# A change to a kernel

A Trainium2 kernel in raw Bass. Each change is traced through the code before it is run; then its result is given, and at the end why.

## The inputs

From the reference program:

~~~python
D_MODEL = 1024
BATCH = 1
SEQ = 512
DEPTH = 1
SB_HEADS = 8
SB_HEAD_DIM = 64
SB_WIDTH = SB_HEADS * SB_HEAD_DIM
SB_BLOCK = 128
GLA_HEADS = 4
GLA_DK = 64
GLA_DV = 128
GLA_KW = GLA_HEADS * GLA_DK
GLA_VW = GLA_HEADS * GLA_DV
GLA_RANK = 16
GLA_TAU = 16.0
GLA_CHUNK = 64
D_FF = 2816
CONV_WIDTH = 3
EPS = 1e-6
IN_SIZES = (SB_WIDTH, SB_WIDTH, SB_WIDTH,
            GLA_KW, GLA_KW, GLA_VW, GLA_VW,
            GLA_RANK,
            D_MODEL, D_MODEL)
IN_TOTAL = sum(IN_SIZES)
DEPTH_2 = 2
GRID_W = 64
POOL_WINDOWS = (2, 4, 8, 16)
N_POOL_GROUPS = 4
POOL_GROUP_DIM = D_MODEL // 8
POOL_DIM = N_POOL_GROUPS * POOL_GROUP_DIM
ATT_HEADS = 8
ATT_KV_HEADS = 2
ATT_HEAD_DIM = D_MODEL // 16
ATT_Q_DIM = ATT_HEADS * ATT_HEAD_DIM
ATT_KV_DIM = ATT_KV_HEADS * ATT_HEAD_DIM
Q_BLOCK = 128
ROPE_THETA = 10000.0
EVEN_IN_DIM = POOL_DIM + ATT_Q_DIM + 2 * ATT_KV_DIM
EVEN_MIX_DIM = POOL_DIM + ATT_Q_DIM
MLSTM_HEADS = 8
MLSTM_QK_DIM = D_MODEL // 16
N_GATES = 4 * MLSTM_HEADS
def setup_inputs(seed=0):
    out = dict(first_inputs(seed))
    for name, value in second_inputs(seed + 1).items():
        if name != "x":
            out[name + "_2"] = value
    return out
def setup_inputs(seed=0):
    import zlib
    import numpy as np
    out = dict(_drawn_inputs(seed))
    spreads = {}
    factors = {'norm_mix_g': 2.862,
     'b_gate': 8.0,
     'b_alpha': 3.321,
     'gla_norm_g': 7.572,
     'norm_ffn_g': 3.556,
     'conv_b': 8.0,
     'ev_b_pool_2': 5.955,
     'ev_q_gain_2': 8.0,
     'ev_k_gain_2': 8.0,
     'od_conv_b_2': 24.249}
    for name, (base, spread) in spreads.items():
        noise = np.random.default_rng([zlib.crc32(name.encode()), seed]).standard_normal(out[name].shape)
        drawn = base * np.exp(spread * noise) if base else spread * noise
        out[name] = __import__('jax').numpy.asarray(drawn.astype(out[name].dtype))
    for name, factor in factors.items():
        out[name] = (out[name] * factor).astype(out[name].dtype)
    return out
~~~

## The kernel

This version passes the check below. Parts that the changes do not touch are left out, as marked.

~~~python
from contextlib import ExitStack
import math
import numpy as np
import concourse.bass as bass
from concourse import mybir
F = mybir.dt.float32
R = mybir.dt.float32r
ALU = mybir.AluOpType
ACT = mybir.ActivationFunctionType
AX_X = mybir.AxisListType.X
P = 128
T = 512
TB = T // P
D = 1024
KT = D // P
FF = 2816
HALF = FF // P // 2
# ... lines 18 to 20 left out
SB_H, SB_D = 8, 64
# ... lines 22 to 53 left out
C0, KIND, COUNT = {}, {}, {}
_c = 0
for _name, _k, _cnt in STAGES:
    C0[_name], KIND[_name], COUNT[_name] = _c, _k, _cnt
# ... lines 58 to 67 left out
def build(nc, xT, w2048, w1024, w1408, ada, c_d, par_d, cst_d, gla_d, rope_d, pool_d, outT):
    with ExitStack() as ctx:
        def sb(name, shape, dt=F):
            return ctx.enter_context(nc.sbuf_tensor(name, shape, dt))
        def sem(name):
            return ctx.enter_context(nc.semaphore(name))
        h = sb("h", [P, KT, T])
        xh, xl = sb("xh", [P, KT, T], R), sb("xl", [P, KT, T], R)
        raw = sb("raw", [P, 2, 2048])
        wh, wl = sb("wh", [P, 2, 2048], R), sb("wl", [P, 2, 2048], R)
        zh, zl = sb("zh", [P, HALF, T], R), sb("zl", [P, HALF, T], R)
# ... lines 79 to 85 left out
        arena = sb("arena", [P, 32, T])
        pairs = ctx.enter_context(nc.psum_tensor("pairs", [P, 4, T], F))
        aux = ctx.enter_context(nc.psum_tensor("aux", [P, 4, T], F))
        def pc(name, i=0, n=1):
            return par[:, PAR_COLS[name][0] + i:PAR_COLS[name][0] + i + n]
# ... lines 91 to 94 left out
        raw_full = [sem("raw_full0"), sem("raw_full1")]
        hi_done, lo_done = sem("hi_done"), sem("lo_done")
        mm_done = sem("mm_done")
        drained = sem("drained")
        consts, par_in = sem("consts"), sem("par_in")
        x_in = [sem(f"x_in{i}") for i in range(4)]
# ... lines 101 to 106 stand in the diff
            c0 = C0[stage]
            c, end = c0 + lo, c0 + (COUNT[stage] if hi is None else hi)
            while c < end and c < 2:
                body(c, c % 2, c - c0)
                c += 1
            pairs_n = (end - c) // 2
            if pairs_n > 1:
                with eng.Fori(0, pairs_n) as i:
                    body(i * 2 + c, c % 2, i * 2 + (c - c0))
                    body(i * 2 + (c + 1), (c + 1) % 2, i * 2 + (c + 1 - c0))
            elif pairs_n == 1:
                body(c, c % 2, c - c0)
                body(c + 1, (c + 1) % 2, c + 1 - c0)
            c += 2 * pairs_n
            if c < end:
                body(c, c % 2, c - c0)
# ... lines 123 to 125 left out
        def s(name):
            if name not in S:
                S[name] = sem(name)
            return S[name]
# ... lines 130 to 132 left out
        NORM_TO = {"n_mix": "sb_q", "n_ffn": "up0", "n_final": "pool_u", "n_e2": "e_up0", "n_o1": "ml_qk",
                   "n_o2": "o_up0"}
        NORM_OF_STAGE = {stage: name for name, stage in NORM_AFTER.items() if stage}
# ... lines 136 to 138 left out
        sq_zero, zeroed = s("sq_zero"), s("zeroed")
        sq_done, sq_acc = s("sq_done"), s("sq_acc")
        sq_sum = s("sq_sum")
        rstd_done = s("rstd_done")
        u_hi, u_ready, u_free = s("u_hi"), s("u_ready"), s("u_free")
# ... lines 144 to 148 left out
        SQ_ACC = arena[:, 26, :]
        GQ_SQ = [arena[:, 8, :], arena[:, 9, :]]
        GQ_ACC = arena[:, 15, :]
        RSTD = arena[:, 30, :]
# ... lines 153 to 171 left out
        def tile_act(a, name, k, slot):
            n = NORM_OF[name]
            if not (is_static(k) and k < 2):
                a.wait_ge(sq_acc, k + (KT * n - 1))
            elif n:
                a.wait_ge(sq_sum, n)
            tile = h[:, bass.ds(k, 1), :].rearrange("p a t -> p (a t)")
            a.activation(SQ[slot], tile, ACT.Square).then_inc(sq_done, 1)
            if name == "n_final":
                if not (is_static(k) and k < 2):
                    a.wait_ge(gq_acc, k - 1)
                else:
                    a.wait_ge(gsc_done, 1)
                a.activation(GQ_SQ[slot], tile, ACT.Square, scale=pc_at("norm_final", k)).then_inc(gq_done, 1)
            elif name == "n_o1" and is_static(k) and k < 2:
                a.wait_ge(mod_done, 4)
            a.activation(u_of(name)[0][:, bass.ds(k, 1), :].rearrange("p a t -> p (a t)"), tile, ACT.Copy,
                         scale=gain_at(name, k)).then_inc(u_hi, 1)
        def square_zero(v, name):
            n = NORM_OF[name]
            if n:
                v.wait_ge(sq_sum, n)
            v.memset(SQ_ACC, 0.0).then_inc(sq_zero, 1)
            v.wait_ge(sq_zero, n + 1)
        def tile_dve(v, name, k, slot):
            n = NORM_OF[name]
            v.wait_ge(sq_done, k + (KT * n + 1))
            if not (is_static(k) and k < 1):
                v.wait_ge(sq_acc, k + KT * n)
            v.tensor_tensor(SQ_ACC, SQ_ACC, SQ[slot], ALU.add).then_inc(sq_acc, 1)
            if name == "n_final":
                v.wait_ge(gq_done, k + 1)
                if not (is_static(k) and k < 1):
                    v.wait_ge(gq_acc, k)
                v.tensor_tensor(GQ_ACC, GQ_ACC, GQ_SQ[slot], ALU.add).then_inc(gq_acc, 1)
            v.wait_ge(u_hi, k + (KT * n + 1))
# ... lines 208 to 251 stand in the diff
            if name == "n_final":
                a.activation(RBOTH, LNV, ACT.Exp, scale=-1.0).then_inc(f_r1, 1)
                a.activation(RSTD, LNV, ACT.Exp, scale=-0.5).then_inc(f_r1, 1)
                a.wait_ge(f_step, 2)
                a.activation(LN2, LN2, ACT.Ln, scale=1.0 / D, bias=pc("eps")).then_inc(f_step, 1)
                a.wait_ge(f_step, 4)
                a.activation(RSTD_PS, LN2, ACT.Exp, scale=-0.5).then_inc(s("norm_ln"), 1)
                a.activation(RBOTH, LN2, ACT.Exp, scale=-0.5).then_inc(rstd_done, 1)
            else:
                a.activation(RSTD_PS, LNV, ACT.Exp, scale=-0.5).then_inc(s("norm_ln"), 1)
                a.activation(RSTD, LNV, ACT.Exp, scale=-0.5).then_inc(rstd_done, 1)
            c0 = C0[NORM_TO[name]]
            if NORM_TO[name] in ADA_OF:
                ada_first(a, NORM_TO[name])
            for k in range(KT):
                a.wait_ge(xn_done, KT * n + k + 1)
                if name in SHIFTED:
                    if k < KT - 1:
                        a.wait_ge(u_free, (KT - 1) * SHIFTED[name] + k + 1)
                    else:
                        a.wait_ge(mm_done, c0 + 1)
                    a.activation(xh[:, k, :], XN[:, k % 2, :], ACT.Identity, bias=shift_at(name, k)).then_inc(xh_done, 1)
                else:
                    a.activation(xh[:, k, :], XN[:, k % 2, :], ACT.Copy).then_inc(xh_done, 1)
                if k == 2 and name in SHIFTED:
# ... lines 277 to 283 stand in the diff
            n = NORM_OF[name]
            p.wait_ge(ones_in, 16)
            if n:
                p.wait_ge(rstd_done, n)
            p.wait_ge(sq_acc, KT * (n + 1))
            p.matmul(aux[:, 0, :], cm("ones"), SQ_ACC, start=True, stop=True).then_inc(sq_sum, 1)
            if name == "n_final":
                p.wait_ge(gq_acc, KT)
                p.matmul(aux[:, 2, :], cm("ones"), GQ_ACC, start=True, stop=True).then_inc(f_step, 1)
        def shift_pe(p, name, slot):
            p.wait_ge(sh_lo, SHIFTED[name] + 1)
            for k in range(KT):
                for w in (wh, wl):
                    mm = p.matmul(aux[0:2, 1, 0:256], shs[:, k, :], w[:, slot, k * 256:(k + 1) * 256],
                                  start=(k == 0 and w is wh), stop=(k == KT - 1 and w is wl),
                                  skip_group_check=True)
            mm.then_inc(sh_mm, 1)
        def shift_sum_pe(p, name):
            p.wait_ge(sh_row, SHIFTED[name] + 1)
            for m in range(2):
# ... lines 304 to 321 stand in the diff
                    p.matmul(pairs[:, 2 * slot + m, :], wh[:, slot, at:at + P], uh[:, k, :], start=(k == 0), stop=False)
                    p.matmul(pairs[:, 2 * slot + m, :], wl[:, slot, at:at + P], uh[:, k, :], start=False, stop=False)
                    mm = p.matmul(pairs[:, 2 * slot + m, :], wh[:, slot, at:at + P], ul[:, k, :], start=False,
                                  stop=(k == KT - 1))
                if k < KT - 1:
                    if name in SHIFTED:
# ... lines 328 to 334 stand in the diff
            if name in SHIFTED:
                shift_sum_pe(p, name)
        def renorm_dve(v, name):
            n, c = NORM_OF[name], C0[NORM_TO[name]]
            slot = c % 2
            both = pairs[:, 2 * slot:2 * slot + 2, :]
# ... lines 341 to 350 stand in the diff
                v.tensor_tensor(both, both, rstd, ALU.mult).then_inc(rn_step, 1)
                v.wait_ge(sh_mm, 2 * q + 2)
                v.tensor_copy(wsh[:, :], aux[:, 1, 256:258]).then_inc(sh_sum, 1)
                v.wait_ge(rn_step, q + 1)
                v.wait_ge(sh_sum, q + 1)
                if name == "n_final":
                    for m in range(2):
                        ins = v.tensor_scalar(UP[:, m, PAD:PAD + T], pairs[:, 2 * slot + m, :], wsh[:, m:m + 1], None,
                                              ALU.add)
                        if m == 0:
                            ins.then_inc(renormed, 1)
                    ins.then_inc(drained, 1)
                    return
                for m in range(2):
# ... lines 365 to 370 stand in the diff
                v.wait_ge(sh_hi, SHIFTED[name] + 1)
                v.tensor_tensor(shs[:, :, 1], shift_at(name, 0, KT), shs[:, :, 0].bitcast(F), ALU.subtract
                                ).then_inc(sh_lo, 1)
            if name == "n_final":
                v.wait_ge(f_r1, 1)
                v.wait_ge(f_step, 1)
                v.tensor_tensor(LN2, aux[:, 2, :], RBOTH, ALU.mult).then_inc(f_step, 1)
# ... lines 378 to 383 stand in the diff
                        v.wait_ge(x_ready, KT * n + k - 1)
                    v.scalar_tensor_tensor(XN[:, k % 2, :], h[:, k, :], gain_at(name, k), RSTD_PS, ALU.mult, ALU.mult
                                           ).then_inc(xn_done, 1)
                if k:
                    v.wait_ge(xh_done, KT * n + k)
                    src, dst = XN[:, (k - 1) % 2, :], xl[:, k - 1, :]
                    hi = xh[:, k - 1, :].bitcast(F)
                    if name in SHIFTED:
                        v.scalar_tensor_tensor(dst, src, shift_at(name, k - 1), hi, ALU.add, ALU.subtract
# ... lines 393 to 400 stand in the diff
            if not (is_static(c) and c < 2):
                a.wait_ge(mm_done, c - 1)
            a.activation(wh[:, slot, :], raw[:, slot, :], ACT.Copy).then_inc(hi_done, 1)
        def linear_pe(p, stage, ready=None, norm=None, lo=0, hi=None, mid=None):
# ... lines 405 to 418 stand in the diff
                            at = k * 256 + m * P
                            mm = p.matmul(pairs[:, 2 * slot + m, :], w[:, slot, at:at + P], (xh, xl)[part][:, k, :],
                                          start=(k == 0 and w is wh and part == 0), stop=(k == KT - 1 and part == 1))
                mm.then_inc(mm_done, 1)
# ... lines 423 to 429 stand in the diff
                    p.wait_ge(hid_done, l + (UP_N[stage] * HALF - 1))
                else:
                    p.wait_ge(drained, c - 1)
                src = (zh, zl) if stage in ("att_out", "ml_out") else (xh, xl)
                if kind in ("F", "KV"):
                    for m in range(2 if kind == "F" else 1):
# ... lines 436 to 445 left out
                if kind in ("T", "KV"):
                    n = 256 if kind == "T" else P
                    for tb in range(TB):
# ... lines 449 to 454 left out
                        for k in range(KT):
                            if in_halves and tb == 0 and k == KT // 2:
                                p.wait_ge(lo_done, c + 1)
# ... lines 458 to 462 left out
                if kind in ("S", "B", "D"):
                    src = (xh, xl) if kind == "S" else (zh, zl)
                    tiles = {"S": [range(KT)], "B": [range(4), range(4, 8)], "D": [range(HALF)]}[kind]
                    for m, ks in enumerate(tiles):
                        for k in ks:
                            for w, part in passes:
                                mm = p.matmul(pairs[:, 2 * slot + m, :], w[:, slot, k * P:(k + 1) * P],
                                              src[part][:, k, :],
                                              start=(k == ks[0] and w is wh and part == 0),
                                              stop=(k == ks[-1] and part == 1))
# ... lines 473 to 479 stand in the diff
                halves = stage in HALF_OF
                src = (zh, zl) if kind in ("B", "D") or stage in ("att_out", "ml_out") else (xh, xl)
                tiles = {"F": [range(KT)] * 2, "B": [range(4), range(4, 8)], "D": [range(HALF)]}[kind]
                for m, ks in enumerate(tiles):
                    for k in ks:
                        if m == 0 or kind == "B":
                            p.wait_ge(*ready(k))
                        if stage == "out" and m == 0 and k == KT // 2:
                            p.wait_ge(lo_done, c + 1)
                        at = k * 256 + m * P if kind == "F" else k * P
                        for w, part in passes:
                            mm = p.matmul(pairs[:, 2 * slot + m, :], w[:, slot, at:at + P], src[part][:, k, :],
                                          start=(k == ks[0] and w is wh and part == 0),
                                          stop=(k == ks[-1] and part == 1))
# ... lines 494 to 500 stand in the diff
            elif stage in UP_N:
                chunk_loop(p, stage, body, hi=2)
                chunk_loop(p, stage, body, lo=2)
            elif ready:
                chunk_loop(p, stage, first_z, hi=1)
                chunk_loop(p, stage, body, lo=1)
            else:
                chunk_loop(p, stage, body, lo=lo, hi=hi)
        def hi_only(a, stage):
            last = 1 if end_of(stage) == N_CHUNKS else 0
            norm = NORM_OF_STAGE.get(stage)
            lo = 1 if KIND[stage] == "D" else 0
            def body(c, slot, l):
                if not (KIND[stage] == "D" and is_static(l) and l == 0):
                    hi_part(a, c + 1, 1 - slot)
                if norm and KIND[stage] == "D":
                    if is_static(l) and l == 0:
                        return
                    a.wait_ge(drained, c)
                    tile_act(a, norm, l - 1, 1 - slot)
                elif norm:
                    a.wait_ge(res_half, l + (HALF_OF[stage] + 1))
                    tile_act(a, norm, l * 2, 0)
                    a.wait_ge(drained, c + 1)
                    tile_act(a, norm, l * 2 + 1, 1)
            if norm:
                chunk_loop(a, stage, body, hi=3)
                chunk_loop(a, stage, body, lo=3, hi=COUNT[stage] - last)
                if KIND[stage] == "D":
                    a.wait_ge(drained, end_of(stage))
                    tile_act(a, norm, KT - 1, (end_of(stage) - 1) % 2)
            else:
                chunk_loop(a, stage, body, lo=lo, hi=COUNT[stage] - last)
        def drain_copy(v, stage, dst, scale=1.0, lo=0):
            def body(c, slot, l):
                v.wait_ge(mm_done, c + 1)
                src = pairs[:, 2 * slot:2 * slot + 2, :]
                if KIND[stage] == "T":
                    src = src.rearrange("p b (t n) -> p (b t) n", n=256)
                v.tensor_scalar(dst(l), src, scale, None, ALU.mult).then_inc(drained, 1)
            chunk_loop(v, stage, body, lo=lo)
        def drain_residual(v, stage, gate=None):
            norm = NORM_OF_STAGE.get(stage)
            def add(l, ps):
# ... lines 545 to 548 left out
            def body(c, slot, l, before=True):
                if KIND[stage] == "D":
                    v.wait_ge(mm_done, c + 1)
                    add(l, pairs[:, 2 * slot:2 * slot + 1, :]).then_inc(drained, 1)
# ... lines 553 to 556 left out
                else:
                    v.wait_ge(mm_half, l + (HALF_OF[stage] + 1))
                    add(l * 2, pairs[:, 2 * slot:2 * slot + 1, :]).then_inc(res_half, 1)
                    if before:
                        tile_dve(v, norm, l * 2 - 1, 1)
                    v.wait_ge(mm_done, c + 1)
                    add(l * 2 + 1, pairs[:, 2 * slot + 1:2 * slot + 2, :]).then_inc(drained, 1)
# ... lines 564 to 587 left out
        def up_open_act(a, stage):
            slot = C0[stage] % 2
            a.wait_ge(renormed, NORM_OF[NORM_INTO[stage]])
            if stage == "up0":
                a.activation(apad[slot][:, 2:T + 2], pairs[:, 2 * slot, :], ACT.Copy).then_inc(a_copied, 1)
            else:
                a.activation(ACTV[:, slot, :], pairs[:, 2 * slot, :], ACT.Silu).then_inc(act_done, 1)
# ... lines 595 to 597 left out
        def up_act(a, stage):
# ... lines 599 to 602 left out
            def body(c, slot, l, ahead=True, open_=True):
                f = l + n0
                if open_:
                    a.wait_ge(mm_done, c + 1)
                if first:
                    if open_:
                        a.activation(apad[slot][:, 2:T + 2], pairs[:, 2 * slot, :], ACT.Copy).then_inc(a_copied, 1)
# ... lines 610 to 613 left out
                else:
                    if open_:
                        a.activation(ACTV[:, slot, :], pairs[:, 2 * slot, :], ACT.Silu).then_inc(act_done, 1)
# ... lines 617 to 620 left out
                a.activation(zh[:, bass.ds(l, 1), :], HID[:, slot:slot + 1, :], ACT.Copy).then_inc(hid_hi, 1)
# ... lines 622 to 632 left out
        def up_dve(v, stage):
# ... lines 634 to 636 left out
            def body(c, slot, l):
                f = l + n0
                if first:
                    v.wait_ge(a_copied, f + 1)
                    w = lambda tap: pc_at("conv_w", l + (tap * 22 + half))
                    v.tensor_scalar(CONV[:, slot, :], apad[slot][:, 0:T], w(0), pc_at("conv_b", l + half),
                                    ALU.mult, ALU.add).then_inc(conv_step, 1)
                    v.wait_ge(conv_step, f * 2 + 1)
                    v.scalar_tensor_tensor(CONV[:, slot, :], apad[slot][:, 1:T + 1], w(1), CONV[:, slot, :],
                                           ALU.mult, ALU.add).then_inc(conv_step, 1)
                    v.wait_ge(conv_step, f * 2 + 2)
                    v.scalar_tensor_tensor(CONV[:, slot, :], apad[slot][:, 2:T + 2], w(2), CONV[:, slot, :],
                                           ALU.mult, ALU.add).then_inc(conv_done, 1)
# ... lines 650 to 653 left out
                v.tensor_tensor(zl[:, bass.ds(l, 1), :], HID[:, slot:slot + 1, :],
                                zh[:, bass.ds(l, 1), :].bitcast(F), ALU.subtract).then_inc(drained, 1)
# ... lines 656 to 671 left out
        def ada_load(sp, stage, slot, l):
            for i in range(ADA_OF[stage][1]):
                A, at = ada_at(stage, slot, l, i)
                if not (is_static(A) and A < ADA_SLOTS):
                    sp.wait_ge(ada_done, A - (ADA_SLOTS - 1))
                sp.dma_start(ada_raw[:, at, :], ada[bass.ds(A, 1), :, :].rearrange("a p n -> p (a n)")
                             ).then_inc(ada_full[at], 16)
        def ada_dve(v, stage, slot, l):
            for i in range(ADA_OF[stage][1]):
                A, at = ada_at(stage, slot, l, i)
                v.wait_ge(ada_full[at], A * 4 + (16 - 4 * at))
                v.scalar_tensor_tensor(ada_raw[:, at, :], ada_raw[:, at, :], 1.0, cond_row[:, :], ALU.mult, ALU.mult,
                                       accum_out=mod_raw[:, bass.ds(A, 1)]).then_inc(ada_done, 1)
# ... lines 685 to 692 left out
        SBQ, SBK = arena[:, 0:4, :], arena[:, 4:8, :]
# ... lines 694 to 1058 left out
        def gla_act(a):
# ... lines 1060 to 1078 left out
            def hi(l):
# ... lines 1080 to 1112 left out
        def gla_dve(v):
# ... lines 1114 to 1135 left out
            def scaled(j):
                for hd in (2 * j, 2 * j + 1):
                    v.wait_ge(g_rs, hd + 1)
                    if j:
                        v.wait_ge(z_lo, 4 + hd - 1)
                    t = G_T[:, hd % 2, :]
                    v.scalar_tensor_tensor(t, aux[:, hd % 2, :], pc("gla_g", hd), G_RS[:, hd % 2, :], ALU.mult, ALU.mult
                                           ).then_inc(g_t1, 1)
                    v.wait_ge(g_t1, hd + 1)
                    v.tensor_tensor(t, t, GR[hd], ALU.mult).then_inc(g_t2, 1)
                for hd in (2 * j, 2 * j + 1):
                    v.wait_ge(z_hi, 4 + hd + 1)
                    v.tensor_tensor(zl[:, 4 + hd, :], G_T[:, hd % 2, :], zh[:, 4 + hd, :].bitcast(F), ALU.subtract
                                    ).then_inc(z_lo, 1)
# ... lines 1150 to 1238 left out
        def pool_u_dve(v, l):
# ... lines 1240 to 1247 left out
            for g in (2 * l, 2 * l + 1):
                done = sum(i + 2 for i in range(g))
# ... lines 1250 to 1385 left out
        def kv_pe(p, m, k0=0, k1=KT):
            slot = C_KV % 2
            if m == 0 and k0 == 0:
                p.wait_ge(lo_done, C_KV + 1)
# ... lines 1390 to 1395 left out
            if k1 == KT:
                mm.then_inc(mm_done if m else kv_half, 1)
# ... lines 1398 to 1478 left out
        def front_act(a):
# ... lines 1480 to 1492 left out
            a.wait_ge(mm_done, C_KV + 1)
            a.activation(A_VT, V_BANK, ACT.Copy).then_inc(drained, C_KV + 1 - C_Q)
            a.wait_ge(v_turned, 1)
            a.activation(AV, V_TURN.rearrange("p (b n) -> p b n", n=P), ACT.Copy).then_inc(v_copied, 1)
        def att_act(a):
# ... lines 1498 to 1505 left out
            def copy_t(n):
# ... lines 1507 to 1511 left out
                a.activation(APT[n // 2 % 2][:, :, (n % 2) * P:(n % 2 + 1) * P],
                             aux[:, 0:2, :].rearrange("p j (s t) -> p (j s) t", t=P), ACT.Copy).then_inc(e_tc, 1)
            def out_hi(pr):
                a.wait_ge(valued, 2 * (pr + 1))
                a.activation(zh[:, 4 + pr, :], aux[:, 2 + pr % 2, :], ACT.Copy).then_inc(z_hi, 1)
# ... lines 1517 to 1545 left out
        def att_dve(v):
# ... lines 1547 to 1557 left out
            for n in range(AN):
# ... lines 1559 to 1566 left out
                ins.then_inc(e_pn, 1)
                if n == 0:
                    pool_lo_dve(v, 2)
                    pool_lo_dve(v, 3)
# ... lines 1571 to 1577 stand in the diff
        flat = arena[:, :, :].rearrange("p a b -> p (a b)")
        MVX = flat[:, 0:TB * ML_H * 129].rearrange("p (b h n) -> p b h n", b=TB, n=129)
        MQK = arena[:, 9:17, :]
        CPAD = [arena[:, 17 + 2 * i:19 + 2 * i, :].rearrange("p a b -> p (a b)")[:, 0:T + 4] for i in range(4)]
        CO = aux[:, 0:4, :]
        m_conv, m_silu = sem("m_conv"), sem("m_silu")
        def conv5_dve(v):
# ... lines 1585 to 1589 left out
            def body(c, slot, l):
                if is_static(l) and l == 0:
                    v.wait_ge(renormed, NORM_OF["n_o1"])
                v.wait_ge(mm_done, c + 1)
# ... lines 1594 to 1598 left out
                for m in range(2):
# ... lines 1600 to 1605 left out
                    for tap in range(1, 5):
# ... lines 1607 to 1612 left out
                        v.scalar_tensor_tensor(out, src0, w(tap), src1, ALU.mult, ALU.add).then_inc(m_conv, 1)
# ... lines 1614 to 1631 left out
        def v_drain(v, l):
# ... lines 1633 to 1636 left out
            v.wait_ge(mm_done, c + 1)
# ... lines 1638 to 1641 left out
        def rows_dve(v):
            b = pairs[:, 2 * (C_G % 2), :]
            r40 = lambda n: rows[n][0:GROW, :]
            v.wait_ge(mm_done, C_G + 1)
            v.tensor_scalar(r40("gi"), b[0:GROW, :], pc("gate_b", 0)[0:GROW], None, ALU.add).then_inc(m_gate, 1)
            v.tensor_scalar(r40("gf"), b[64:64 + GROW, :], pc("gate_b", 1)[64:64 + GROW], -1.0,
                            ALU.add, ALU.mult).then_inc(drained, 1)
# ... lines 1649 to 1653 left out
        def scans_dve(v):
# ... lines 1655 to 1666 left out
            v.tensor_tensor(r40("u"), r40("gi"), r40("sum"), ALU.add).then_inc(m_row, 1)
# ... lines 1668 to 1672 left out
            v.tensor_tensor(r40("m"), r40("mx"), r40("sum"), ALU.subtract).then_inc(m_row, 1)
# ... lines 1674 to 1685 left out
        def em_act(a):
            a.wait_ge(m_row, M_ROW["floor"])
            a.activation(rows["m"][0:GROW, :], rows["m"][0:GROW, :], ACT.Exp, scale=-1.0).then_inc(m_em, 1)
# ... lines 1689 to 1716 left out
        def ml_load_out(sp):
            sp.wait_ge(m_row, M_ROW["neg"])
            for d in range(2):
                sp.dma_start(mx_rows[:, d, :], rows["mx"][32 * d:32 * d + ML_H, :]).then_inc(mx_out, 16)
            sp.wait_ge(mx_out, 32)
        def ml_load(sp, first, last):
            for hf in range(first, last):
                pr, half = hf // 2, hf % 2
                if hf >= 2:
                    sp.wait_ge(k_ar, 2 * (hf - 1))
                for j in range(2):
                    sp.dma_start(arena[:, 24 + 2 * (hf % 2) + j, :].rearrange("p (d t) -> p d t", d=2),
                                 mx_rows[2 * pr + j:2 * pr + j + 1, :, half * 2 * P:(half + 1) * 2 * P]
                                 .to_broadcast([P, 2, 2 * P])).then_inc(mx_full[hf % 2], 16)
# ... lines 1731 to 1799 left out
        def ml_act(a):
# ... lines 1801 to 1805 left out
            for n in range(MN + 2):
# ... lines 1807 to 1816 left out
                if n >= 2:
# ... lines 1818 to 1823 left out
                    a.activation(M_RS[q % 2], M_MS[q % 2], ACT.Ln, scale=1.0 / P, bias=pc("eps")).then_inc(k_ln, 1)
                    a.wait_ge(k_ln, q + 1)
                    a.activation(M_RS[q % 2], M_RS[q % 2], ACT.Exp, scale=-0.5).then_inc(k_rs, 1)
# ... lines 1827 to 1838 left out
        def ml_dve(v):
# ... lines 1840 to 1845 left out
            for n in range(1, MN + 2):
                if n < MN:
                    ml_weighted_dve(v, n)
                if n >= 2:
                    q = n - 2
                    v.wait_ge(k_t1, q + 1)
                    for j in range(2):
                        t = MH[q % 3][:, j, :]
                        v.scalar_tensor_tensor(t, pv_bank(q)[:, j, 129:129 + P], M_RC[q % 3][:, j, 1:2], t,
                                               ALU.mult, ALU.add).then_inc(k_hs, 1)
# ... lines 1856 to 1872 left out
        def ml_o_act(a):
            def body(c, slot, l):
                hi_part(a, c + 1, 1 - slot)
                a.wait_ge(mm_done, c + 1)
# ... lines 1877 to 1880 left out
                a.activation(zh[:, bass.ds(l * 2, 2), :], OV[:, 2 * slot:2 * slot + 2, :], ACT.Copy).then_inc(z_hi, 1)
            chunk_loop(a, "ml_o", body)
        def ml_o_dve(v):
            def body(c, slot, l):
# ... lines 1885 to 1891 left out
                v.tensor_tensor(zl[:, bass.ds(l * 2, 2), :], OV[:, 2 * slot:2 * slot + 2, :],
                                zh[:, bass.ds(l * 2, 2), :].bitcast(F), ALU.subtract).then_inc(drained, 1)
# ... lines 1894 to 1899 left out
        def _(sp):
            sp.dma_start(par[:, :], par_d).then_inc(par_in, 16)
            def x_load(i):
                sp.dma_start(h[:, 2 * i:2 * i + 2, :], xT[:, 2 * i * T:(2 * i + 2) * T]
                             .rearrange("p (k t) -> p k t", t=T)).then_inc(x_in[i], 16)
            x_load(0)
            for stage, kind, _ in STAGES:
                w = WIDTH[kind]
                if stage == "g_q":
                    sp.wait_ge(drained, end_of("sb_q"))
                    sp.dma_start(G_CST[:, 0:GLA_W], gla_d).then_inc(gla_in, 16)
                def body(c, slot, l):
# ... lines 1912 to 1926 stand in the diff
                    sp.dma_start(raw[:, slot, 0:w], streams[w][bass.ds(l + ROW0[stage], 1), :, :]
                                 .rearrange("a p n -> p (a n)")).then_inc(raw_full[slot], 16)
                if stage == "ml_o":
                    ml_load_out(sp)
                    ml_load(sp, 0, 2)
                    chunk_loop(sp, stage, body, hi=2)
                    ml_load(sp, 2, MN // 2)
# ... lines 1934 to 1936 left out
                else:
                    chunk_loop(sp, stage, body, hi=2)
                    if stage == "out":
                        sp.wait_ge(drained, end_of("branch"))
                    else:
                        sp.wait_ge(z_lo, 16)
# ... lines 1943 to 1945 left out
            for k in range(KT):
                sp.wait_ge(drained, C0["o_down1"] + k + 1)
                sp.dma_start(outT[:, k * T:(k + 1) * T], h[:, k, :]).then_inc(stored, 16)
            sp.wait_ge(stored, 16 * KT)
        @block.gpsimd
        def _(g):
            for stage, kind, _ in STAGES:
                w = WIDTH[kind]
                def body(c, slot, l):
# ... lines 1955 to 1961 stand in the diff
                        g.tensor_tensor(wl[:, 1, HW:2 * HW], raw[:, 1, HW:2 * HW], wh[:, 1, HW:2 * HW].bitcast(F),
                                        ALU.subtract).then_inc(lo_done, 1)
                        return
                    g.wait_ge(hi_done, c + 1)
                    g.tensor_tensor(wl[:, slot, 0:w], raw[:, slot, 0:w], wh[:, slot, 0:w].bitcast(F), ALU.subtract
                                    ).then_inc(lo_done, 1)
                def body_halves(c, slot, l):
                    g.wait_ge(hi_done, c + 1)
                    for at, done in ((0, half_lo), (HW, lo_done)):
                        g.tensor_tensor(wl[:, slot, at:at + HW], raw[:, slot, at:at + HW],
                                        wh[:, slot, at:at + HW].bitcast(F), ALU.subtract).then_inc(done, 1)
# ... lines 1973 to 1975 left out
                elif stage == "ml_o":
                    ml_gpsimd(g)
                    chunk_loop(g, stage, body)
                else:
                    chunk_loop(g, stage, body)
        @block.scalar
        def _(a):
            first_act(a)
# ... lines 1984 to 1990 stand in the diff
            hi_only(a, "out")
            norm_act(a, "n_ffn", mid=lambda: up_open_act(a, "up0"))
            for i in range(2):
                up_act(a, f"up{i}")
                hi_only(a, f"down{i}")
# ... lines 1996 to 2019 left out
            hi_only(a, "ml_out")
            norm_act(a, "n_o2", mid=lambda: up_open_act(a, "o_up0"))
            for i in range(2):
                up_act(a, f"o_up{i}")
                hi_only(a, f"o_down{i}")
        @block.vector
# ... lines 2026 to 2032 stand in the diff
            branch_dve(v)
            v.wait_ge(cond_done, 1)
            drain_residual(v, "out")
# ... lines 2036 to 2040 left out
            for i in range(2):
                up_dve(v, f"up{i}")
                if i == 1:
                    mod_dve(v, 0)
                    v.wait_ge(mod_done, 2)
                    v.tensor_tensor(gsc[:, :], pc("norm_final", 0, KT), mod[:, 0, 8:16], ALU.mult).then_inc(gsc_done, 1)
# ... lines 2047 to 2075 left out
            drain_residual(v, "ml_out", gate_col(1, 16))
            norm_dve(v, "n_o2")
            for i in range(2):
                up_dve(v, f"o_up{i}")
# ... lines 2080 to 2087 stand in the diff
            linear_pe(p, "out", lambda k: (drained, C0["branch"] + k + 1))
            for i in range(2):
                linear_pe(p, f"up{i}", norm="n_ffn" if i == 0 else None)
                linear_pe(p, f"down{i}", lambda k: (drained, C0[f"up{i}"] + k + 1))
            front_pe(p)
            att_pe(p)
            linear_pe(p, "att_out", lambda k: (z_lo, 8 + k + 1))
            for i in range(2):
                linear_pe(p, f"e_up{i}", norm="n_e2" if i == 0 else None)
                linear_pe(p, f"e_down{i}", lambda k: (drained, C0[f"e_up{i}"] + k + 1))
# ... lines 2098 to 2111 left out
            linear_pe(p, "ml_out", lambda k: (drained, C0["ml_o"] + k // 2 + 1))
            for i in range(2):
                linear_pe(p, f"o_up{i}", norm="n_o2" if i == 0 else None)
                linear_pe(p, f"o_down{i}", lambda k: (drained, C0[f"o_up{i}"] + k + 1))
# ... lines 2116 to 2140 left out
def pool_reciprocals():
    t = np.arange(T)
    rows = []
    for w in (2, 4, 8, 16):
        lo, hi = np.clip(t - w // 2, 0, T), np.clip(t + w - w // 2, 0, T)
# ... lines 2146 to 2150 left out
    at = np.cumsum([0, 512, 512, 512, 256, 256, 512, 512, 16, 1024, 1024])
# ... lines 2152 to 2224 left out
~~~

## The check

Each version is built for the chip and then run in the instruction-level simulator with its race detector on. The run must end, and the outputs must be finite and agree with the reference within bounds. A version can fail by a data race, a semaphore race, a deadlock, NaN or inf, wrong values, a read of memory that it has not written, or a refusal by the build. The simulator fills memory that was never written with NaN and refuses most reads of bytes that still belong to an earlier tile.

## Change 1, to the kernel above

~~~diff
--- before.py
+++ after.py
@@ -101,6 +101,7 @@
         ones_in = sem("ones_in")
         half_in = [sem("half_in0"), sem("half_in1")]
         half_hi, half_lo = sem("half_hi"), sem("half_lo")
+        quarter_in = sem("quarter_in")
         HW = 1024
         stored = sem("stored")
         def chunk_loop(eng, stage, body, lo=0, hi=None):
@@ -208,44 +209,63 @@
             uh, ul = u_of(name)
             v.scalar_tensor_tensor(ul[:, bass.ds(k, 1), :], h[:, bass.ds(k, 1), :], gain_at(name, k),
                                    uh[:, bass.ds(k, 1), :].bitcast(F), ALU.mult, ALU.subtract).then_inc(u_ready, 1)
+        FSQ = [aux[:, 2, :], aux[:, 3, :]]
+        QW = HW // 2
         def first_act(a):
+            def scaled(k):
+                a.wait_ge(x_in[k // 2], 16)
+                a.activation(zh[:, k, :], h[:, k, :], ACT.Copy, scale=pc("norm_mix", k)).then_inc(u_hi, 1)
+            for at, to, done in ((0, QW, half_in[0]), (QW, HW, quarter_in), (HW, 2 * HW, raw_full[0])):
+                a.dma_start(raw[:, 0, at:to], w2048[0:1, :, at:to].rearrange("a p n -> p (a n)")).then_inc(done, 16)
+            a.preload_act_table_set("natural_log_exp_and_others")
             a.wait_ge(par_in, 16)
+            for i in range(2):
+                a.wait_ge((half_in[0], quarter_in)[i], 16)
+                a.activation(wh[:, 0, i * QW:(i + 1) * QW], raw[:, 0, i * QW:(i + 1) * QW], ACT.Copy).then_inc(half_hi, 1)
+                scaled(i)
+            other_half(a, 0)
+            for k in range(2, KT):
+                scaled(k)
+            a.wait_ge(half_in[1], 16)
+            a.activation(wh[:, 1, 0:HW], raw[:, 1, 0:HW], ACT.Copy).then_inc(half_hi, 1)
+            other_half(a, 1)
             for k in range(KT):
-                a.wait_ge(x_in[k // 2], 16)
-                tile_act(a, "n_mix", k, k % 2)
-                if k == 0:
-                    first_half(a, 0)
-                if k == 1:
-                    other_half(a, 0)
-            first_half(a, 1)
-            other_half(a, 1)
-        def first_half(a, c):
-            a.wait_ge(half_in[c], 16)
-            a.activation(wh[:, c, 0:HW], raw[:, c, 0:HW], ACT.Copy).then_inc(half_hi, 1)
+                if k >= 2:
+                    a.wait_ge(sq_acc, k - 1)
+                a.activation(FSQ[k % 2], h[:, k, :], ACT.Square).then_inc(sq_done, 1)
         def other_half(a, c):
             a.wait_ge(raw_full[c], 16)
             a.activation(wh[:, c, HW:2 * HW], raw[:, c, HW:2 * HW], ACT.Copy).then_inc(hi_done, 1)
         def first_dve(v):
+            v.memset(WARM, 0.0)
+            square_zero(v, "n_mix")
             v.wait_ge(par_in, 16)
-            square_zero(v, "n_mix")
             for k in range(KT):
-                tile_dve(v, "n_mix", k, k % 2)
-                if k == 0:
-                    v.wait_ge(half_hi, 1)
-                    v.tensor_tensor(wl[:, 0, 0:HW], raw[:, 0, 0:HW], wh[:, 0, 0:HW].bitcast(F), ALU.subtract
+                if k < 2:
+                    at = slice(k * QW, (k + 1) * QW)
+                    v.wait_ge(half_hi, k + 1)
+                    v.tensor_tensor(wl[:, 0, at], raw[:, 0, at], wh[:, 0, at].bitcast(F), ALU.subtract
                                     ).then_inc(half_lo, 1)
-                if k == 1:
+                if k == 2:
                     v.wait_ge(hi_done, 1)
                     v.tensor_tensor(wl[:, 0, HW:2 * HW], raw[:, 0, HW:2 * HW], wh[:, 0, HW:2 * HW].bitcast(F),
                                     ALU.subtract).then_inc(lo_done, 1)
+                v.wait_ge(u_hi, k + 1)
+                v.scalar_tensor_tensor(zl[:, k, :], h[:, k, :], pc("norm_mix", k), zh[:, k, :].bitcast(F),
+                                       ALU.mult, ALU.subtract).then_inc(u_ready, 1)
+            for k in range(KT):
+                v.wait_ge(sq_done, k + 1)
+                if k:
+                    v.wait_ge(sq_acc, k)
+                v.tensor_tensor(SQ_ACC, SQ_ACC, FSQ[k % 2], ALU.add).then_inc(sq_acc, 1)
         def norm_act(a, name, mid=None):
             n = NORM_OF[name]
-            if n:
-                ahead = C0[NORM_TO[name]] + 1
-                hi_part(a, ahead, ahead % 2)
+            ahead = C0[NORM_TO[name]] + (1 if n else 2)
+            hi_part(a, ahead, ahead % 2)
             if name in SHIFTED:
                 a.activation(shs[:, :, 0], shift_at(name, 0, KT), ACT.Copy).then_inc(sh_hi, 1)
-            a.preload_act_table_set("natural_log_exp_and_others")
+            if n:
+                a.preload_act_table_set("natural_log_exp_and_others")
             a.wait_ge(sq_sum, n + 1)
             a.activation(LNV, aux[:, 0, :], ACT.Ln, scale=1.0 / D, bias=pc("eps")).then_inc(s("norm_ln"), 1)
             a.wait_ge(s("norm_ln"), 2 * n + 1)
@@ -277,7 +297,7 @@
                     a.wait_ge(sh_mm, 2 * SHIFTED[name] + 1)
                     a.activation(shr[:, :], aux[0:2, 1, 0:256], ACT.Copy).then_inc(sh_row, 1)
                 if k == 4:
-                    hi_part(a, c0 + 2, c0 % 2)
+                    hi_part(a, ahead + 1, (ahead + 1) % 2)
                     if mid:
                         mid()
         def norm_sum_pe(p, name):
@@ -304,18 +324,36 @@
                 mm = p.matmul(aux[:, 1, 256 + m:257 + m], shr[:, m * P:(m + 1) * P], cm("ones")[0:2, 0:1],
                               start=True, stop=True, skip_group_check=True)
             mm.then_inc(sh_mm, 1)
+        WARM = arena[:, 28, :]
+        def first_pe(p):
+            p.wait_ge(sq_zero, 1)
+            for _ in range(5):
+                p.matmul(pairs[:, 2, :], WARM[:, 0:P], WARM, start=True, stop=True)
+            for c in range(2):
+                for k in range(KT):
+                    if c == 0 and k < 4:
+                        p.wait_ge(half_lo, k // 2 + 1)
+                    elif c and k < 4:
+                        p.wait_ge(half_lo, 3)
+                    else:
+                        p.wait_ge(lo_done, c + 1)
+                    p.wait_ge(u_ready, k + 1)
+                    for m in range(2):
+                        at = k * 256 + m * P
+                        for w, u in ((wh, zh), (wl, zh), (wh, zl)):
+                            mm = p.matmul(pairs[:, 2 * c + m, :], w[:, c, at:at + P], u[:, k, :],
+                                          start=(k == 0 and w is wh and u is zh), stop=(k == KT - 1 and u is zl))
+                    if k == KT - 1:
+                        mm.then_inc(mm_done, 1)
+                    if c == 1 and k == 1:
+                        norm_sum_pe(p, "n_mix")
         def norm_first_pe(p, name):
             n, c = NORM_OF[name], C0[NORM_TO[name]]
             slot = c % 2
             uh, ul = u_of(name)
-            if c:
-                p.wait_ge(lo_done, c + 1)
-                p.wait_ge(drained, c - 1)
+            p.wait_ge(lo_done, c + 1)
+            p.wait_ge(drained, c - 1)
             for k in range(KT):
-                if c == 0 and k == 0:
-                    p.wait_ge(half_lo, 1)
-                if c == 0 and k == KT // 2:
-                    p.wait_ge(lo_done, 1)
                 p.wait_ge(u_ready, KT * n + k + 1)
                 for m in range(2):
                     at = k * 256 + m * P
@@ -328,7 +366,7 @@
                         mm.then_inc(u_free, 1)
                 else:
                     mm.then_inc(mm_done, 1)
-                if k == (2 if c else 4):
+                if k == 2:
                     norm_sum_pe(p, name)
                 if k == 5 and name in SHIFTED:
                     shift_pe(p, name, slot)
@@ -341,10 +379,7 @@
             rstd = (RBOTH if name == "n_final" else RSTD).rearrange("p (a t) -> p a t", a=1).to_broadcast([P, 2, T])
             v.wait_ge(rstd_done, n + 1)
             v.wait_ge(mm_done, c + 1)
-            if name == "n_mix":
-                v.scalar_tensor_tensor(SBQ[:, 0:2, :], both, SB_D ** -0.5, rstd, ALU.mult, ALU.mult
-                                       ).then_inc(drained, 1)
-            elif name == "n_ffn":
+            if name == "n_ffn":
                 v.tensor_tensor(both, both, rstd, ALU.mult).then_inc(renormed, 1)
             else:
                 q = SHIFTED[name]
@@ -365,6 +400,12 @@
                     out = pairs[:, 2 * slot + m, :]
                     ins = v.tensor_scalar(out, out, wsh[:, m:m + 1], None, ALU.add)
                 ins.then_inc(renormed, 1)
+        def first_renorm(v, c):
+            rstd = RSTD.rearrange("p (a t) -> p a t", a=1).to_broadcast([P, 2, T])
+            v.wait_ge(rstd_done, 1)
+            v.wait_ge(mm_done, c + 1)
+            v.scalar_tensor_tensor(SBQ[:, 2 * c:2 * c + 2, :], pairs[:, 2 * c:2 * c + 2, :], SB_D ** -0.5, rstd,
+                                   ALU.mult, ALU.mult).then_inc(drained, 1)
         def norm_dve(v, name):
             n = NORM_OF[name]
             if name in SHIFTED:
@@ -378,6 +419,8 @@
                 v.wait_ge(f_step, 3)
                 v.tensor_tensor(LN2, LN2, LNV, ALU.add).then_inc(f_step, 1)
             v.wait_ge(s("norm_ln"), 2 * n + 2)
+            if name == "n_mix":
+                first_renorm(v, 0)
             for k in range(KT + 1):
                 if k < KT:
                     if k >= 2:
@@ -393,8 +436,10 @@
                                                ).then_inc(x_ready, 1)
                     else:
                         v.tensor_tensor(dst, src, hi, ALU.subtract).then_inc(x_ready, 1)
-                if k == 5:
+                if k == 5 and n:
                     renorm_dve(v, name)
+                elif k == 5:
+                    first_renorm(v, 1)
             v.wait_ge(x_ready, KT * (n + 1))
         def hi_part(a, c, slot):
             a.wait_ge(raw_full[slot], c * 8 + (16 if slot == 0 else 8))
@@ -405,14 +450,9 @@
             kind = KIND[stage]
             passes = ((wh, 0), (wl, 0), (wh, 1))
             def second(c, slot, l):
-                if c > 1:
-                    p.wait_ge(lo_done, c + 1)
-                    p.wait_ge(drained, c - 1)
+                p.wait_ge(lo_done, c + 1)
+                p.wait_ge(drained, c - 1)
                 for k in range(KT):
-                    if c == 1 and k == 0:
-                        p.wait_ge(half_lo, 2)
-                    if c == 1 and k == KT // 2:
-                        p.wait_ge(lo_done, 2)
                     p.wait_ge(x_ready, KT * NORM_OF[norm] + k + 1)
                     for m in range(2):
                         for w, part in passes:
@@ -423,7 +463,7 @@
             def body(c, slot, l):
                 in_halves = stage == "ml_v" and is_static(l) and l == 0
                 if in_halves:
-                    p.wait_ge(half_lo, 4)
+                    p.wait_ge(half_lo, 5)
                 else:
                     p.wait_ge(lo_done, c + 1)
                 if stage in UP_N and not (is_static(l) and l < 2):
@@ -473,7 +513,7 @@
                 mm.then_inc(mm_done, 1)
             def first_z(c, slot, l):
                 if stage == "out":
-                    p.wait_ge(half_lo, 3)
+                    p.wait_ge(half_lo, 4)
                 else:
                     p.wait_ge(lo_done, c + 1)
                 p.wait_ge(drained, c - 1)
@@ -494,7 +534,10 @@
                     if halves and m == 0:
                         mm.then_inc(mm_half, 1)
                 mm.then_inc(mm_done, 1)
-            if norm is not None:
+            if norm == "n_mix":
+                chunk_loop(p, stage, second, hi=1)
+                chunk_loop(p, stage, body, lo=1)
+            elif norm is not None:
                 norm_first_pe(p, norm)
                 chunk_loop(p, stage, second, lo=1, hi=2)
                 chunk_loop(p, stage, body, lo=2)
@@ -1571,7 +1614,7 @@
                     rope_k_dve(v, 1)
                 if 4 <= n < 4 + KT:
                     v.scalar_tensor_tensor(h[:, n - 4, :], h[:, n - 4, :], pc("norm_final", n - 4), RSTD, ALU.mult,
-                                           ALU.mult).then_inc(s("h_final"), 1)
+                                           ALU.mult)
                 if n % TB == 2 and n > 2:
                     out_lo(n // TB - 1)
             out_lo(ATT_H // 2 - 1)
@@ -1912,15 +1955,15 @@
                     if not (is_static(c) and c < 2):
                         sp.wait_ge(lo_done, c - 1)
                     else:
-                        sp.dma_start(raw[:, slot, 0:HW], w2048[c:c + 1, :, 0:HW].rearrange("a p n -> p (a n)")
-                                     ).then_inc(half_in[c], 16)
-                        sp.dma_start(raw[:, slot, HW:2 * HW], w2048[c:c + 1, :, HW:2 * HW]
-                                     .rearrange("a p n -> p (a n)")).then_inc(raw_full[slot], 16)
                         if c == 0:
                             for i in range(1, 4):
                                 x_load(i)
+                        else:
+                            sp.dma_start(raw[:, slot, 0:HW], w2048[c:c + 1, :, 0:HW].rearrange("a p n -> p (a n)")
+                                         ).then_inc(half_in[c], 16)
+                            sp.dma_start(raw[:, slot, HW:2 * HW], w2048[c:c + 1, :, HW:2 * HW]
+                                         .rearrange("a p n -> p (a n)")).then_inc(raw_full[slot], 16)
                             sp.dma_start(cst[:, 0:P], cst_d[:, 0:P]).then_inc(ones_in, 16)
-                        else:
                             sp.dma_start(cst[:, P:], cst_d[:, P:]).then_inc(consts, 16)
                             sp.dma_start(cond_row[:, :], c_d.to_broadcast([P, D])).then_inc(cond_in, 16)
                         return
@@ -1955,7 +1998,8 @@
                     if is_static(c) and c == 0:
                         return
                     if is_static(c) and c == 1:
-                        g.wait_ge(half_hi, 2)
+                        g.wait_ge(lo_done, 1)
+                        g.wait_ge(half_hi, 3)
                         g.tensor_tensor(wl[:, 1, 0:HW], raw[:, 1, 0:HW], wh[:, 1, 0:HW].bitcast(F), ALU.subtract
                                         ).then_inc(half_lo, 1)
                         g.wait_ge(hi_done, 2)
@@ -1984,7 +2028,7 @@
             norm_act(a, "n_mix")
             a.wait_ge(cond_in, 16)
             a.activation(cond_row[:, :], cond_row[:, :], ACT.Silu).then_inc(cond_done, 1)
-            hi_only(a, "sb_k")
+            hi_part(a, 4, 0)
             sb_act(a)
             gla_act(a)
             branch_act(a)
@@ -2026,7 +2070,6 @@
         def _(v):
             first_dve(v)
             norm_dve(v, "n_mix")
-            drain_copy(v, "sb_q", lambda l: SBQ[:, bass.ds(l * 2, 2), :], SB_D ** -0.5, lo=1)
             drain_copy(v, "sb_k", lambda l: SBK[:, bass.ds(l * 2, 2), :])
             sb_dve(v)
             gla_dve(v)
@@ -2080,8 +2123,8 @@
                 drain_residual(v, f"o_down{i}", gate_col(1, 40))
         @block.tensor
         def _(p):
-            linear_pe(p, "sb_q", norm="n_mix")
-            linear_pe(p, "sb_k")
+            first_pe(p)
+            linear_pe(p, "sb_k", norm="n_mix")
             sb_pe(p)
             gla_pe(p)
             linear_pe(p, "branch", lambda k: (z_lo, k + 1))
~~~

### Trace

1. Hunks in order.
 - New semaphore `quarter_in`.
 - `first_act`/`first_dve`: chunk 0's weights are loaded on the scalar queue in columns 0:512, 512:1024 and 1024:2048. Scaled tiles go to `zh`/`zl`, squares to aux banks 2 and 3. `WARM` is memset. The table preload moves here.
 - `norm_act`: `ahead` is c0+2 for n_mix, and the second `hi_part` is `ahead + 1`.
 - `first_pe`: five warm matmuls into pairs bank 2, then chunks 0 and 1 from zh/zl.
 - `norm_first_pe` and `renorm_dve` lose the n_mix branches; `first_renorm` appears, called before the loop and at k==5.
 - `second` loses its c==1 waits; `half_lo` constants move 4→5 and 3→4.
 - `linear_pe` gets an n_mix branch.
 - `h_final` loses its increment.
 - sync: chunk 0 loads removed, the `ones_in` load moved to c==1.
 - gpsimd c==1: waits `lo_done` 1 and `half_hi` 3.
 - Tail calls: `hi_part(a, 4, 0)`, sb_q drain removed, sb_k carries norm n_mix.

2. Weight loads of chunk 0. Scalar DMAs write raw slot 0 and add 16 to `half_in[0]`, `quarter_in` and `raw_full[0]`. Each is waited at the full 16 before its copy. `raw_full[0]` is next raised by sync for c=2, after `sp.wait_ge(lo_done, c - 1)`, that is 1. That increment follows `hi_done` 1, which follows `raw_full[0]` at 16. So the two queues' increments are ordered, and `hi_part(a, 2, 0)` waits for 2*8+16 = 32. The same `lo_done` 1 protects raw slot 0: Vector's earlier quarter subtractions precede it on one in-order engine.

3. Quarters against k. A tile k occupies columns k*256 on; QW = 512 holds k 0,1 and then 2,3. PE waits `half_lo` at k//2+1: 1,1,2,2; k=4..7 wait `lo_done` 1, columns 1024:2048. Vector raises `half_lo` at k=0 and k=1, after `half_hi` 1 and 2. At k=2 it waits `hi_done` 1; scalar issues `other_half(a, 0)` before `scaled(2)`, so no cycle exists there.

4. Can `half_lo` or `lo_done` be met by the wrong increment? GpSimd's third `half_lo` comes after `g.wait_ge(lo_done, 1)`, which Vector gives after both of its `half_lo`. Its `lo_done` 2 follows as well. Chunk 1 on PE waits `half_lo` 3 for k<4 and `lo_done` 2 after. Total at start is 3 rather than 2, so out needs 4 and ml_v 5; both constants moved. `half_hi` 3 is scalar's copy of chunk 1, its third increment.

5. zh/zl readiness. `scaled(k)` waits `x_in[k // 2]`, with par_in awaited earlier on both engines. Vector waits `u_hi` k+1 and writes zl; PE waits `u_ready` k+1. Eight tiles fit in HALF = 11. Chunk 1's waits hold at once. Start is only on k=0 wh/zh, stop on k=7 for zl, each m in its own bank. Totals of u_hi, u_ready, sq_done and sq_acc remain 8, as later norms with KT*n expect.

6. Squares in PSUM. ACT writes FSQ fp32 in banks aux 2/3. For k=2 it waits sq_acc 1, meaning tile 0 was added; k=7 waits 6, meaning tile 5 was added. Vector waits sq_done k+1, so while it reads one bank ACT writes the other. The add has one PSUM input and SQ_ACC in SBUF, which is legal. Its own accumulator is waited by `sq_acc` k. Later ACT work in aux follows `sq_sum`, and that follows sq_acc 8, so whichever bank RSTD_PS holds is free of squares by then.

7. WARM. Is `v.memset(WARM, 0.0)`, without an increment, covered for PE? The following SQ_ACC memset carries `sq_zero`, and the Trainium skill's PSUM page calls the VectorE queue strict FIFO while semaphore updates fire on completion; `renorm_dve` uses a similar last-instruction increment. PE waits 1. Operands are both fp32, 128 stationary columns and 512 moving ones: one bank. Pairs bank 2 is restarted by chunk 1 on the same engine. Other tenants of arena row 28 stand partly in left-out lines; the n_mix norm's later writes follow sq_sum, which PE gives after the warm matmuls.

8. Does the scalar stream block? `norm_act`: `hi_part(a, 2, 0)` waits mm_done 1. Chunk 0 needs only u_ready 8 and lo_done 1, both reachable. Then sq_sum 1: PE in chunk 1 at k==1 waits ones_in, sq_acc 8. Sync issues ones in its c==1 body without any wait. At k=4 `hi_part(a, 3, 1)` waits raw_full[1] at 32 and mm_done 2. Sync's c=3 load needs lo_done 2; PE's chunk 1 needs nothing of the x tiles. Both close. `hi_part(a, 4, 0)` then waits mm_done 3, from `second` at c=2, which needs x_ready 8.

9. Vector stream. After norm_ln 2, `first_renorm(v, 0)` waits rstd_done 1 and mm_done 1; scalar gives rstd before its tile loop. It reads pairs 0:2 into SBQ 0:2, drained 1. At k=5, mm_done 2 and pairs 2:4 go to SBQ 2:4, drained 2. Scalar's `hi_part` at k=4 also waits for mm_done 2, besides raw_full[1] at 32. PE c=2 waits drained 1 before pairs 0:2; body c=3 waits drained 2 and lo_done 4. Banks stay disjoint between reader and writer. sb_q has 512/256 = 2 chunks, so removing its drain leaves nothing uncopied.

10. Weight slots. wh slot 0 is rewritten after mm_done 1, slot 1 after mm_done 2, and GpSimd writes wl after hi_done 3 and 4. The old sb_k copies were chunks 3 and 4; now 2 and 3 are in the norm and 4 after it. None is doubled or missing. For n>0, (ahead+1)%2 equals c0%2, unchanged.

11. Removed waits. `norm_first_pe` now only sees large c, so unconditional lo_done and drained hold. Renorm of n_mix used `drained`, never `renormed`; that count stands. The preload moved before Copies and Squares; Ln and Exp for n_mix find the same set active, as nothing in between names another function.

12. `h_final` no longer rises. A surviving wait on it would hang, but no printed line waits; some lines are left out. The h writes at n=4..11 precede later Vector increments of z_lo, and att_out matmuls need those before any residual touches h. A semaphore is dropped as one is added, so the count need not grow.

13. Weighing: the counters, slots and banks all close for chunks 0 to 4. The riskiest new access is PE's read of WARM and wl in quarters, closed by `p.wait_ge(sq_zero, 1)` and `p.wait_ge(half_lo, k // 2 + 1)`. What stays open is an unseen wait on h_final or an unseen tenant of row 28. The forecast is that the version passes.

Verdict before the run: it passes the check (chance of passing: 83 in 100).

### Result

The version passed the check. It also gave the right result on a Trainium2 chip.

## Why change 1 passed

A near version failed with a semaphore race:

~~~text
SemaphoreRace: Activation (I-1158) waits for semaphore $113 half_in0 >= 16, which can be met by Activation (I-1152) (incremented it to 16) and also by Activation (I-1153) (incremented it to 32): on hardware the wait may pass after either.
~~~

From that version to this one:

~~~diff
--- before.py
+++ after.py
@@ -102,4 +102,5 @@
         half_in = [sem("half_in0"), sem("half_in1")]
         half_hi, half_lo = sem("half_hi"), sem("half_lo")
+        quarter_in = sem("quarter_in")
         HW = 1024
         stored = sem("stored")
@@ -215,10 +216,10 @@
                 a.wait_ge(x_in[k // 2], 16)
                 a.activation(zh[:, k, :], h[:, k, :], ACT.Copy, scale=pc("norm_mix", k)).then_inc(u_hi, 1)
-            for at, to, done in ((0, QW, half_in[0]), (QW, HW, half_in[0]), (HW, 2 * HW, raw_full[0])):
+            for at, to, done in ((0, QW, half_in[0]), (QW, HW, quarter_in), (HW, 2 * HW, raw_full[0])):
                 a.dma_start(raw[:, 0, at:to], w2048[0:1, :, at:to].rearrange("a p n -> p (a n)")).then_inc(done, 16)
             a.preload_act_table_set("natural_log_exp_and_others")
             a.wait_ge(par_in, 16)
             for i in range(2):
-                a.wait_ge(half_in[0], 16 * (i + 1))
+                a.wait_ge((half_in[0], quarter_in)[i], 16)
                 a.activation(wh[:, 0, i * QW:(i + 1) * QW], raw[:, 0, i * QW:(i + 1) * QW], ACT.Copy).then_inc(half_hi, 1)
                 scaled(i)
@@ -1614,5 +1615,5 @@
                 if 4 <= n < 4 + KT:
                     v.scalar_tensor_tensor(h[:, n - 4, :], h[:, n - 4, :], pc("norm_final", n - 4), RSTD, ALU.mult,
-                                           ALU.mult).then_inc(s("h_final"), 1)
+                                           ALU.mult)
                 if n % TB == 2 and n > 2:
                     out_lo(n // TB - 1)
~~~

The weak place is chunk 0's arrival. `first_act` issues its three scalar-queue DMAs with no wait between them, then copies columns 0:512 and 512:1024 separately. Issue order does not keep a later load's early engine completions from landing before an earlier load is complete. Each load now has its own semaphore, `half_in[0]`, `quarter_in` or `raw_full[0]`, and `a.wait_ge((half_in[0], quarter_in)[i], 16)` names the load that wrote the columns about to be copied.

The near version put both quarters on `half_in[0]` and waited for 16, then 32. Its message says the wait `half_in0 >= 16` can be met by I-1152, which took the count to 16, or by I-1153, which took it to 32. These are likely the two quarter loads, and I-1158 the first copy. The rule comes from the message and from the skill's DMA page: with two DMAs in flight on one semaphore, the second's early engine completions can fill the first's count, so stale bytes may be read. The near version on a chip: not run.

Downstream, the new order holds by counts. PE's `p.wait_ge(half_lo, k // 2 + 1)` matches two 256-column tiles per quarter, and GpSimd's `g.wait_ge(lo_done, 1)` keeps its third `half_lo` behind Vector's two.

The trace in hindsight. The forecast was right. Step 2 decided it: three loads, three semaphores, each waited at its full 16; it did not spell out that a shared counter would have broken the quarters. Steps 3 and 4 closed the consumers. The rest of step 7, on other tenants of arena row 28, and step 12, on a surviving wait for `h_final`, leaned on left-out lines. The pass settles both for the simulator: no race on that row was reported and no wait hung. The correct result on the chip agrees with this, though one right run proves no order.

To carry over. When a load is split so that its first part can be used early, check that each part in flight has its own semaphore and that each copy waits on the one for exactly its columns, since a count on a shared DMA semaphore below the full total of all the loads in flight does not say which part landed.
